# A change to a kernel

A Trainium2 kernel in raw Bass. Each change is traced through the code before it is run; then its result is given, and at the end why.

## The inputs

From the reference program:

~~~python
D_MODEL = 1024
BATCH = 1
SEQ = 512
DEPTH = 2
GRID_W = 64
CTX_LEN = 256
N_MIXERS = 2
N_CONV_LAYERS = (DEPTH + 1) // 2
N_ATTN_LAYERS = DEPTH // 2
CONV_WIDTH = 31
HEAD_DIM = 64
N_HEADS = D_MODEL // HEAD_DIM
N_KV_HEADS = N_HEADS // 4
GQA_GROUP = N_HEADS // N_KV_HEADS
QKV_DIM = (N_HEADS + 2 * N_KV_HEADS) * HEAD_DIM
WINDOW = 128
BLOCK = 128
ROPE_BASE = 10000.0
D_FF = 2816
FFN_CONV_WIDTH = 3
EPS = 1e-6
NEG = -1e30
DEPTH_2 = 1
MEM_LEN = 256
RMS_EPS = 1e-6
F_GROUPS = 8
F_GROUP_DIM = 64
F_WIDTH = F_GROUPS * F_GROUP_DIM
MLA_HEADS = 8
QK_NOPE_DIM = 64
QK_ROPE_DIM = 32
V_HEAD_DIM = 64
Q_LORA_RANK = 384
KV_LORA_RANK = 256
ROPE_THETA = 10000.0
Q_BLOCK = 128
MLA_OUT = MLA_HEADS * V_HEAD_DIM
MIX_WIDTH = F_WIDTH + MLA_OUT
IN_WIDTH = F_WIDTH + Q_LORA_RANK + KV_LORA_RANK + QK_ROPE_DIM
IN_SPLITS = (F_WIDTH, F_WIDTH + Q_LORA_RANK, F_WIDTH + Q_LORA_RANK + KV_LORA_RANK)
MEM_HEADS = 4
MEM_HEAD_DIM = D_MODEL // MEM_HEADS
N_EXPERTS = 16
CAPACITY_FACTOR = 2
def setup_inputs(seed=0):
    out = dict(first_inputs(seed))
    for name, value in second_inputs(seed + 1).items():
        if name != "x":
            out[name + "_2"] = value
    return out
def setup_inputs(seed=0):
    import zlib
    import numpy as np
    out = dict(_drawn_inputs(seed))
    spreads = {}
    factors = {'norm1_g': 3.033,
     'conv_b_pw1': 7.6,
     'conv_b_dw': 4.733,
     'conv_ln_g': 2.764,
     'conv_ln_b': 7.015,
     'conv_b_pw2': 5.133,
     'attn_sink': 64.0,
     'ffn_b_dw': 3.63,
     'g_mix_2': 4.56,
     'g_q_lat_2': 8.0,
     'g_kv_lat_2': 8.0,
     'g_mem_q_2': 8.0,
     'g_mem_kv_2': 8.0,
     'g_ffn_2': 4.058,
     'g_final_2': 8.017}
    for name, (base, spread) in spreads.items():
        noise = np.random.default_rng([zlib.crc32(name.encode()), seed]).standard_normal(out[name].shape)
        drawn = base * np.exp(spread * noise) if base else spread * noise
        out[name] = jnp.asarray(drawn.astype(out[name].dtype))
    for name, factor in factors.items():
        out[name] = (out[name] * factor).astype(out[name].dtype)
    return out
~~~

## The kernel

This version passes the check below. Parts that the changes do not touch are left out, as marked.

~~~python
import collections
import math
from contextlib import contextmanager
import numpy as np
import concourse.bass as bass
from concourse import mybir
F32 = mybir.dt.float32
F32R = mybir.dt.float32r
I32 = mybir.dt.int32
ACT = mybir.ActivationFunctionType
ALU = mybir.AluOpType
AX = mybir.AxisListType
P = 128
D = 1024
KD = D // P
HALF_K = KD // 2
LAT, CTX = 512, 256
# ... lines 18 to 30 left out
BLOCK = 128
# ... lines 32 to 69 left out
class Program:
# ... lines 71 to 87 left out
        self.top = nc.sbuf_usable_end // 64 * 64
        self.small = base
        self.small_end = base + 8192
        at = self.small_end
# ... lines 92 to 96 left out
        self.SPARE = self.at("RAWPARTS", [P, RAWS, SLOT], F32R, at)
# ... lines 98 to 108 left out
        self.IDENT = self.keep("IDENT", [P, P], F32)
# ... lines 110 to 115 left out
        self.PS = nc.alloc_psum_tensor("PS", [P, 4, 1024], F32)
# ... lines 117 to 119 left out
    def at(self, name, shape, dtype, offset):
        size = 4 * math.prod(shape[1:])
        assert offset % 32 == 0 and offset + size <= self.top, (name, offset, size, self.top)
        return self.nc.alloc_sbuf_tensor_at(name, shape, dtype, offset=offset)
# ... lines 124 to 131 left out
    def region(self, start, end):
        return Region(self, start, end)
# ... lines 134 to 153 left out
        self.prog, self.at_, self.end = prog, (start + 31) // 32 * 32, end
    def take(self, name, shape, dtype=F32):
        t = self.prog.at(f"{name}_{self.prog.stage_no}", shape, dtype, self.at_)
        self.at_ += (4 * math.prod(shape[1:]) + 31) // 32 * 32
        assert self.at_ <= self.end, (name, self.at_ - self.end)
        return t
def f32(ap):
    return ap.bitcast(F32)
# ... lines 162 to 194 left out
    at = g.base + s + SPLITS
# ... lines 196 to 207 left out
    at = g.base + s + SPLITS
# ... lines 209 to 227 left out
def multiply(prog, pe, g, i, s, xh, xl, segments, psum_free, before=0, ready=None):
# ... lines 229 to 242 left out
def multiply_all(prog, pe, g, xh, xl, segments, psum_free, ready, wait=lambda i, s: None, before=0):
# ... lines 244 to 265 left out
def multiply_first(prog, pe, g, xh, xl, segments, psum_free, ready, wait=lambda i, s: None, before=0):
# ... lines 267 to 282 left out
    prog.first_ring = prog.at("ADAW_0", [P, ADA_RING, 4 * 512], F32, prog.arena + 45536)
# ... lines 284 to 307 left out
LATER_RING = 3
# ... lines 309 to 314 left out
    def __init__(self, prog, first, end, ring, rows, products=None, turned_at=None, sem=None, landed=None, begun=0):
        self.prog, self.first, self.rounds, self.begun = prog, first, end - first, begun
        self.slots, self.rows = ring, rows
# ... lines 318 to 323 left out
        self.used, self.kept, self.turned = sem("ada_used"), sem("ada_kept"), sem("ada_turned")
# ... lines 325 to 350 left out
        at = 32 * (self.first + i)
# ... lines 352 to 365 left out
        prog = self.prog
# ... lines 367 to 390 left out
    at = 0
# ... lines 392 to 397 left out
    at = 0
# ... lines 399 to 403 left out
    for rows, _, cols, a, b in blocks(segments):
        last = pe.matmul(sums[rows, cols], prog.ONES[:, 0:32], x(a, b), start=start, stop=stop)
    return last
def spread_blocks(prog, pe, wide, narrow, segments):
    for rows, cols, _, a, b in blocks(segments):
        pick = prog.IDENT[:, rows.start:rows.start + 1].to_broadcast([P, P])
# ... lines 410 to 418 left out
    def __init__(self, prog, gain, shift, segments, reg=None):
        self.prog, self.gain, self.shift, self.segments = prog, gain, shift, segments
        self.tok = tok = segments[-1][1]
        self.out_hi, self.out_lo = prog.XNH, prog.XNL
        reg = reg or prog.region(prog.tmp, prog.top)
# ... lines 424 to 443 left out
        for to, of in narrow_parts(self.segments):
# ... lines 445 to 487 left out
        self.prog, self.sq, self.total = prog, squares, total
        prog.squares = total
# ... lines 490 to 504 left out
    reg = prog.region(prog.arena, prog.arena + 12 * tok)
# ... lines 506 to 535 left out
def conv_tap(prog, dve, steps, chunk, tap, others=0):
# ... lines 537 to 544 left out
def gated_convolution(prog, g, before):
    with prog.block("pw1") as block:
        before = before(prog.region(prog.arena, prog.arena + 26624))
        reg = prog.region(prog.arena, prog.top)
        V = prog.V = reg.take("V", [P, KD, VROOM])
        C = prog.C = reg.take("C", [P, DVE_CHUNKS, CLEN])
        prog.convolved = lambda k: C[:, k, :] if k < DVE_CHUNKS else V[:, k, 0:CLEN]
        sig = reg.take("SIG", [P, 2, TOK])
        rows = prog.at("ADAR_2", [P, 512], F32, prog.small_end + 24576)
# ... lines 554 to 564 left out
        ring = prog.at("ADAW_2", [P, LATER_RING, 4 * 512], F32, prog.small_end + 2 * 24576)
# ... lines 566 to 568 left out
        PS = prog.PS
# ... lines 570 to 751 left out
class LayerNormSilu:
    def __init__(self, prog):
        self.prog = prog
        reg = prog.region(prog.arena + 58464, prog.arena + 71392)
        self.tmp = reg.take("TMP", [P, 2, TOK])
        self.full = reg.take("FULL", [P, 2, TOK])
        reg = prog.region(prog.arena + 79584, prog.top)
        self.narrow = reg.take("NARROW", [P, 2, TOK // 4])
        rows = reg.take("ADAR", [P, 512])
# ... lines 761 to 771 left out
        for to, of in narrow_parts(BOTH):
# ... lines 773 to 782 left out
        for to, of in narrow_parts(BOTH):
# ... lines 784 to 945 left out
def conv_ffn(prog, ups, downs, layer, segments, gate, before, follow=None, totals=None):
# ... lines 947 to 949 left out
        reg = prog.region(prog.arena, prog.tmp)
# ... lines 951 to 955 left out
        per = ups[0].n + downs[0].n
        def first(grp, down):
            return per * grp + (ups[0].n if down else 0)
        after = follow and follow(psum_free, 2 * per)
# ... lines 960 to 1105 left out
def window_qkv(prog, g, before):
    with prog.block("qkv") as block:
        reg = prog.region(prog.arena, prog.top)
# ... lines 1109 to 1113 left out
        prog.MASKS = reg.take("MASKS", [P, 2, 5 * BLOCK])
# ... lines 1115 to 1117 left out
        behind = prog.region(late.at_, late.end)
        ring = late.take("ADAW", [P, LATER_RING, 4 * 512])
        rows = late.take("ADAR", [P, 512])
        part, turned = norm.sq[:, :, 0:LAT], norm.scaled[:, :, 0:LAT]
        PS = prog.PS
# ... lines 1123 to 1131 left out
        tiles = [KT[:, k, 0:LAT] for k in range(2)] + [QT[:, k, :] for k in range(KD)]
# ... lines 1133 to 1249 left out
def window_attention(prog, reg, psum_free, kept, loaded, roped, sined, ada):
    NB = LAT // BLOCK
    STEPS = HEADS // 2 * NB
    BUFS, AT = 3, 8
    T = reg.take("T", [P, BUFS, 2, AT + 5 * BLOCK])
    PT = reg.take("PT", [P, 2, 5, 2, BLOCK])
    stats = reg.take("STATS", [P, BUFS, 2, 4])
    nsink = reg.take("NSINK", [P, HEADS])
    PS = prog.PS
# ... lines 1259 to 1300 left out
        for h, rows in enumerate(halves):
            pe.matmul(PS[:, h, CTX:2 * CTX], prog.QT[rows, t, b * BLOCK:(b + 1) * BLOCK],
                      prog.KT[rows, t // 4, LAT:TOK], start=True, stop=True)
        for h, rows in enumerate(halves):
# ... lines 1305 to 1426 left out
EXPERTS, CAPACITY = 16, 64
# ... lines 1428 to 1430 left out
def mixing_input(prog, w_in, q_up, kv_up, psum_free, base):
    reg = prog.mix = prog.region(prog.arena, prog.top)
# ... lines 1433 to 1438 left out
    prog.mix_end = reg.at_
# ... lines 1440 to 1456 left out
    GROUP_DFT, RSTD = early.take("GROUPDFT", [P, 2, P]), early.take("RSTD", [P, LAT])
    sq = prog.region(prog.mix_end + 14 * LAT * 4, prog.top)
    SQX, SUMX = sq.take("SQX", [P, 2, 2, LAT]), sq.take("SUMX", [P, 2, LAT])
    WF = prog.region(prog.arena + 16384 + 8192 + 4096, prog.top).take("WF", [P, 4, P])
    xn = prog.region(prog.small_end + 24576, prog.small_end + 3 * 24576)
    PT, EO = xn.take("PTF", [P, 4, 2, 4 * P]), xn.take("EO", [P, 4, 2, 4 * P])
    QRAW, V = xn.take("QRAW", [P, 2, LAT]), xn.take("VF", [P, 2, LAT])
    PS = prog.PS
    upper = lambda slot: PS[:, slot, 512:1024]
    sums = upper(0)[:, 0:LAT // 2].rearrange("p (n t) -> p n t", n=2)
# ... lines 1467 to 1474 left out
    stats, first_root, second = prog.sem("stats"), prog.sem("first_root"), prog.sem("second")
# ... lines 1476 to 1484 left out
    def kept(v):
# ... lines 1486 to 1506 left out
    def chunk_on_scalar(act, k):
        if k == 0:
            act.wait_ge(gains, 1)
        act.wait_ge(psum_free, kept(k - KD))
# ... lines 1511 to 1514 left out
        act.activation(SQX[:, k % 2, 1, :], X[:, k, 0:LAT], ACT.Square, scale=final[:, k, :]).then_inc(x_squared, 1)
# ... lines 1516 to 1518 left out
    def low_and_sums(dve, k):
        dve.wait_ge(x_hi, k + 1)
        dve.scalar_tensor_tensor(XNL[:, k, 0:LAT], X[:, k, 0:LAT], prog.GAINS[:, k, :], f32(XNH[:, k, 0:LAT]),
                                 ALU.mult, ALU.subtract).then_inc(x_lo, 1)
        if k >= 1:
# ... lines 1524 to 1526 left out
            dve.tensor_tensor(SUMX[:], SQX[:, 0, :, :] if k == 1 else SUMX[:], SQX[:, k % 2, :, :], ALU.add).then_inc(x_summed, 1)
# ... lines 1528 to 1540 left out
    def on_tensor(pe):
# ... lines 1542 to 1562 left out
        def rotate(r):
            raw, _, v, bank = roped[r]
            pe.wait_ge(psum_free, kept(v))
# ... lines 1566 to 1577 left out
        def turn_values(p):
            pe.wait_ge(psum_free, kept(first_kv + 4 + p))
# ... lines 1580 to 1586 left out
        def sum_squares():
# ... lines 1588 to 1590 left out
            last.then_inc(stats, 1)
# ... lines 1592 to 1614 left out
        pe.wait_ge(psum_free, kept(first_q - 1))
# ... lines 1616 to 1631 left out
    def on_scalar(act):
# ... lines 1633 to 1638 left out
        def keep_fourier(f):
            act.wait_ge(f_made, f + 1)
            t, half = f // 2, f % 2
# ... lines 1642 to 1647 left out
        for v, (g, u) in enumerate(units_of):
# ... lines 1649 to 1651 left out
            if v == 0:
                act.wait_ge(stats, 1)
# ... lines 1654 to 1656 left out
            if v == 2:
                act.wait_ge(wide, 1)
                act.activation(RSTD[:], upper(1), ACT.Copy).then_inc(rstd_kept, 1)
            if v in (3, 4, 5):
                for k in range(2 * v - 6, min(2 * v - 4, 5)):
                    act.wait_ge(psum_free, kept(k))
                    act.activation(SQ[:, k, :], U[:, k, :], ACT.Square).then_inc(squared, 1)
            if v >= first_q:
                act.wait_ge(prog.unit_done, g.base + u + 1)
                act.wait_ge(psum_free, kept(v - 1))
# ... lines 1667 to 1691 left out
    def on_gpsimd(pool):
        pool.wait_ge(tables_done, 2)
        for r, (raw, _, v, _) in enumerate(roped):
            pool.wait_ge(psum_free, kept(v))
# ... lines 1696 to 1698 left out
    def on_vector(dve):
# ... lines 1700 to 1717 left out
        def scale_latents():
            dve.wait_ge(spread, 1)
            for k in range(6):
# ... lines 1721 to 1724 left out
                if k >= 1:
                    dve.wait_ge(hi, k)
                    dve.tensor_tensor(UL[:, k - 1, :], U[:, k - 1, :], f32(UH[:, k - 1, :]), ALU.subtract).then_inc(lo, 1)
# ... lines 1728 to 1762 left out
        def keep_input(v):
            to, by = dest(v)
            dve.wait_ge(prog.unit_done, w_in.base + v + 1)
            dve.scalar_tensor_tensor(to, PS[:, v % 4, 0:LAT], by, RSTD[:], ALU.mult, ALU.mult).then_inc(psum_free, 1)
# ... lines 1767 to 1805 left out
def latent_attention(prog):
    with prog.block("mla") as block:
        reg = prog.region(prog.mix_end, prog.top)
# ... lines 1809 to 1813 left out
        T, PT = (T0, T1), (PT0, PT1)
# ... lines 1815 to 1818 left out
        PS, Y = prog.PS, prog.Y
# ... lines 1820 to 1830 left out
        def rows(i):
# ... lines 1832 to 1917 left out
        def _(dve):
# ... lines 1919 to 1938 left out
            def keep_lo(g):
                for pair in range(2):
                    p = 2 * g + pair
                    dve.wait_ge(out_hi, p + 1)
                    dve.tensor_tensor(prog.XNL[:, 4 + p, 0:LAT], SCALED[:, pair, :], f32(prog.XNH[:, 4 + p, 0:LAT]),
                                      ALU.subtract).then_inc(out_lo, 1)
            minima(0)
            for c in range(4):
                dve.wait_ge(z_hi, c + 1)
                dve.tensor_tensor(prog.XNL[:, c, 0:LAT], (banks + outs)[c].rearrange("p (r m) -> p m r", r=4),
                                  f32(prog.XNH[:, c, 0:LAT]), ALU.subtract).then_inc(z_lo, 1)
# ... lines 1950 to 2002 left out
def memory_inputs(prog, gemms):
    with prog.block("mem_in") as block:
        reg = prog.region(prog.arena, prog.top)
        QM, KM = reg.take("QM", [P, KD, LAT]), reg.take("KM", [P, KD, CTX])
        VF, VT = reg.take("VF", [P, 2, CTX]), reg.take("VT", [P, KD, CTX // P, P])
        NB, RING, DIMS = LAT // BLOCK, 4, MEM_DIM // P
        STEPS = MEM_HEADS * NB
        T, PT, ZEROS = reg.take("T", [P, RING, CTX]), reg.take("PT", [P, 2, CTX]), reg.take("ZEROS", [P, CTX])
        stats = reg.take("STATS", [P, RING, 4])
        SQ, ACC, ROOT = reg.take("SQ", [P, KD, LAT]), reg.take("ACC", [P, LAT]), reg.take("ROOT", [P, LAT // 4])
        SQM, ACCM, ROOTM = reg.take("SQM", [P, KD, CTX]), reg.take("ACCM", [P, CTX]), reg.take("ROOTM", [P, CTX // 4])
        PS, XNH, XNL = prog.PS, prog.XNH, prog.XNL
        upper = lambda slot: PS[:, slot, 512:1024]
        sums, rstd, rstd_m = upper(0)[:, 0:P], upper(1), upper(2)[:, 0:CTX]
# ... lines 2017 to 2023 left out
        squared, gathered, summed, root = prog.sem("squared"), prog.sem("gathered"), prog.sem("summed"), prog.sem("root")
# ... lines 2025 to 2036 left out
        def kept(v):
# ... lines 2038 to 2043 left out
        def _(pe):
            def turn_values(u):
                pe.wait_ge(psum_free, kept(first[2] + u))
# ... lines 2047 to 2051 left out
            def scores(n):
                h, b = n // NB, n % NB
                if b == 0:
                    pe.wait_ge(psum_free, kept(first[3] + DIMS * h + 1))
# ... lines 2056 to 2070 left out
            def values(n):
                h, b = n // NB, n % NB
                if b == 0:
                    if h < 2:
                        pe.wait_ge(psum_free, kept(first[3] + KD - 3 + 2 * h))
# ... lines 2076 to 2085 left out
            for v, (n, g, u) in enumerate(units_of):
# ... lines 2087 to 2098 left out
                if v == first[1] + 1:
                    pe.wait_ge(gathered, KD - 1)
# ... lines 2101 to 2115 left out
        def _(act):
            def square_memory(k):
                act.activation(SQM[:, k, :], memory(prog.X, k), ACT.Square).then_inc(squared_m, 1)
            def exponentials(n):
                act.wait_ge(least, n + 1)
                act.activation(T[:, n % RING, :], T[:, n % RING, :], ACT.Exp, bias=stats[:, n % RING, 0:1], scale=-1.0,
                               accum_out=stats[:, n % RING, 1:2]).then_inc(exped, 1)
            prog.use_table_of(act, ACT.Sqrt)
            for v, (n, g, u) in enumerate(units_of):
# ... lines 2125 to 2137 left out
                if n == 0:
                    act.wait_ge(psum_free, kept(v))
# ... lines 2140 to 2142 left out
                act.wait_ge(psum_free, kept(v - 1))
# ... lines 2144 to 2168 left out
        def _(dve):
# ... lines 2170 to 2175 left out
            def minima(n):
# ... lines 2177 to 2179 left out
                dve.tensor_tensor_reduce(T[:, n % RING, :], upper(n % 2)[:, 0:CTX], ZEROS[:], 1.0, 3e38, ALU.add, ALU.min,
                                         stats[:, n % RING, 0:1]).then_inc(least, 1)
            def normalise(n):
                dve.wait_ge(exped, n + 1)
                dve.reciprocal(stats[:, n % RING, 2:3], stats[:, n % RING, 1:2]).then_inc(sums_inverted, 1)
                dve.wait_ge(sums_inverted, n + 1)
                dve.tensor_scalar(T[:, n % RING, :], T[:, n % RING, :], stats[:, n % RING, 2:3], None, ALU.mult).then_inc(normed, 1)
            def keep_lo(h):
                for d in range(DIMS):
                    dve.wait_ge(out_hi, DIMS * h + d + 1)
                    dve.tensor_tensor(XNL[:, DIMS * h + d, 0:LAT], out(h, d), f32(XNH[:, DIMS * h + d, 0:LAT]),
                                      ALU.subtract).then_inc(out_free, 1)
            def low(k):
                dve.wait_ge(hi, k + 1)
                dve.tensor_tensor(XNL[:, k, 0:LAT], SQ[:, k, :], f32(XNH[:, k, 0:LAT]), ALU.subtract).then_inc(lo, 1)
            for v, (n, g, u) in enumerate(units_of):
# ... lines 2196 to 2212 left out
                if 4 <= v < first[1]:
                    for k in (2 * v - 8, 2 * v - 7):
                        dve.wait_ge(hi_m, k + 1)
                        dve.tensor_tensor(memory(XNL, k), SQM[:, k, :], f32(memory(XNH, k)), ALU.subtract).then_inc(lo_m, 1)
# ... lines 2217 to 2233 left out
            for n in range(STEPS):
                if n + 1 < STEPS:
                    normalise(n + 1)
                if n + 2 < STEPS:
                    minima(n + 2)
# ... lines 2239 to 2251 stand in the diff
    return spots
def ring_slots(units):
    slots, before, use = [], [], []
    last, count = {}, collections.Counter()
    for g in range(units):
        if g < N_SLOTS:
            slot = FIRST_UNITS[g]
# ... lines 2259 to 2266 left out
class Moe:
    def __init__(self, prog):
        at = prog.small_end + 24576
        self.XS = prog.at("XS", [P, KEPT_ROWS, KD, CAPACITY], F32, at)
        half = GROUP * KD * CAPACITY * 4
        self.spare = at + 2 * half + 2 * UNIT * 4
        ring = prog.small_end + 3 * 24576
# ... lines 2274 to 2286 stand in the diff
        self.scratch_end = (prog.top - (EARLY - 1) * UNIT * 4) // 64 * 64
# ... lines 2288 to 2294 stand in the diff
        self.half += [lambda c: prog.X[:, 2 * c:2 * c + 2, LAT:TOK]]
        self.half += [lambda c, t=t: t[:, c * 512:(c + 1) * 512] for t in others]
        self.slots, self.before, self.use = ring_slots(UNITS)
def memory_output(prog, g):
    moe = prog.moe
    with prog.block("router") as block:
# ... lines 2301 to 2310 stand in the diff
        root, inverted, step = prog.sem("root"), prog.sem("inverted"), prog.sem("step")
        logitsT, logits_kept, logits = prog.sem("logitsT"), prog.sem("logits_kept"), prog.sem("logits")
        exped, probs, rows, rows_kept = (prog.sem(n) for n in ("exped", "probs", "rows", "rows_kept"))
        turned, scaled, hT_hi, hT_lo = (prog.sem(n) for n in ("turned", "scaled", "hT_hi", "hT_lo"))
        slots, slot_turned, gate_hi = (prog.sem(n) for n in ("slots", "sturned", "gate_hi"))
        PS, E = prog.PS, slice(0, EXPERTS)
        upper = lambda slot: PS[:, slot, 512:1024]
        gain = prog.prm3("g_ffn", 2)
        blocks_of = [(t, h) for t in range(NT) for h in range(2)]
        spot = lambda n: PS[:, 2 + n // 2 % 2, n % 2 * 512:n % 2 * 512 + 512]
        @block.sync
        def _(sp):
            sp.dma_start(moe.R[:], prog.dram["router"]).then_inc(landed, 16)
            sp.dma_start(moe.IOTA[:], prog.dram["iota"]).then_inc(landed, 16)
# ... lines 2325 to 2338 left out
        def _(pe):
# ... lines 2340 to 2372 left out
            last.then_inc(rows, 1)
# ... lines 2374 to 2382 left out
        def _(act):
            def keep_turned(n):
# ... lines 2385 to 2388 left out
                act.activation(T[:, n % 2, :], spot(n), ACT.Copy, scale=RSTD[:, t:t + 1]).then_inc(scaled, 1)
                act.wait_ge(scaled, n + 1)
                act.activation(HTH[:, t, h * 512:(h + 1) * 512], T[:, n % 2, :], ACT.Copy).then_inc(hT_hi, 1)
            prog.use_table_of(act, ACT.Sqrt)
            for u in range(g.n):
# ... lines 2394 to 2397 left out
                act.activation(SQX[:, u % 2, :], X[:, u, 0:LAT], ACT.Square).then_inc(squared, 1)
            act.wait_ge(logitsT, 1)
            act.activation(LT[E, :], PS[E, 0, 512:1024], ACT.Copy).then_inc(logits_kept, 1)
            act.wait_ge(meant, 1)
            act.activation(RSTD[:], upper(1)[:, 0:NT], ACT.Sqrt, bias=prog.EPSC[:, 0:1]).then_inc(root, 1)
            prog.use_table_of(act, ACT.Exp)
            act.wait_ge(step, 3)
            act.activation(L[:], L[:], ACT.Exp).then_inc(exped, 1)
            act.wait_ge(inverted, 1)
            keep_turned(0)
            act.wait_ge(rows, 1)
# ... lines 2409 to 2416 stand in the diff
        def _(pool):
            for n, (t, h) in enumerate(blocks_of):
                pool.wait_ge(hT_hi, n + 1)
                to = slice(h * 512, (h + 1) * 512)
                pool.tensor_tensor(HTL[:, t, to], T[:, n % 2, :], f32(HTH[:, t, to]), ALU.subtract).then_inc(hT_lo, 1)
        @block.vector
        def _(dve):
            steps = Steps(dve, step)
            def then(instruction):
                steps.did(instruction)
                steps.wait()
            def add_square(k):
                dve.wait_ge(squared, k + 1)
                if k >= 2:
                    dve.wait_ge(summed, k - 1)
                dve.tensor_tensor(SUMX[:], SQX[:, 0, :] if k == 1 else SUMX[:], SQX[:, k % 2, :], ALU.add).then_inc(summed, 1)
            dve.wait_ge(landed, 32)
            dve.tensor_tensor(RG[:, :, E], RG[:, :, E], gain[:, :, 0:1].to_broadcast([P, KD, EXPERTS]), ALU.mult).then_inc(gained, 1)
            for u in range(g.n):
                split_lo_ahead(prog, dve, g, u // 4, u % 4)
                dve.wait_ge(prog.unit_done, g.base + u + 1)
                dve.tensor_tensor(X[:, u, 0:LAT], PS[:, u % 4, 0:LAT], X[:, u, 0:LAT], ALU.add).then_inc(psum_free, 1)
# ... lines 2439 to 2442 left out
            dve.reciprocal(RSTD[:], RSTD[:]).then_inc(inverted, 1)
            dve.wait_ge(inverted, 1)
            dve.wait_ge(logits, 1)
            pl = PS[:, 0, 0:NT * EXPERTS].rearrange("p (t e) -> p t e", e=EXPERTS)
            wide = lambda s: s.unsqueeze(2).to_broadcast([P, NT, EXPERTS])
            then(dve.tensor_tensor(L[:], pl, wide(RSTD[:]), ALU.mult))
            then(dve.reduce_max(stats[:, 0, :], L[:], AX.X))
            then(dve.tensor_tensor(L[:], L[:], wide(stats[:, 0, :]), ALU.subtract))
            dve.wait_ge(exped, 1)
            then(dve.reduce_sum(stats[:, 0, :], L[:], AX.X))
            then(dve.reciprocal(stats[:, 1, :], stats[:, 0, :]))
            dve.tensor_tensor(L[:], L[:], wide(stats[:, 1, :]), ALU.mult).then_inc(probs, 1)
            dve.wait_ge(rows_kept, 1)
            for _ in range(CAPACITY // 8):
                then(dve.max(TOP[E, :], WORK[E, :]))
                then(dve.match_replace(WORK[E, :], TOP[E, :], WORK[E, :], -1.0))
# ... lines 2459 to 2467 stand in the diff
LAST_E = EXPERTS - 1
def first_up(e):
    return PART + ROUND * e
def first_gate(e):
    return 0 if e == 0 else 2 * PART + ROUND * (e - 1)
def first_down(e):
    return 3 * PART + ROUND * e if e < LAST_E else 2 * PART + ROUND * e
def load_unit(prog, sp, g):
    moe = prog.moe
    slot, src = moe.slots[g], prog.dram["experts"][g]
    if len(moe.whole[slot].shape) == 3:
        src = src.rearrange("p (a b) -> p a b", b=TOK - LAT)
    sp.dma_start(moe.whole[slot], src).then_inc(prog.expert_landed[slot], 16)
def experts(prog, last_gain, out):
    moe = prog.moe
    with prog.block("moe") as block:
        reg = prog.region(moe.scratch, moe.scratch_end)
# ... lines 2485 to 2494 stand in the diff
        rows_kept = [prog.sem("rows_kept_by_act"), prog.sem("rows_kept_by_dve")]
        bank = lambda n: prog.PS[:, n // 2, n % 2 * 512:n % 2 * 512 + 512]
        banks = lambda n: prog.PS[:, :, :].rearrange("p s (h t) -> p (s h) t", h=2)[:, n:n + 2, :]
        A_PS, B_PS, AT_PS, BT_PS, Y_PS = (bank(n) for n in (0, 7, 1, 2, 3))
        PAIRS_PS = (banks(4), banks(6), banks(4), banks(6))
        spots = gather_spots()
        G_PS = [bank(4)[:, 0:GROUP * CAPACITY], bank(5)[:, 0:GROUP * CAPACITY]]
        def rows_of(grp, k):
            return XS[:, grp % 2 * GROUP:(grp % 2 + 1) * GROUP, k, :], G_PS[k % 2].rearrange("p (e s) -> p e s", s=CAPACITY)
        done, hot, gated, ranked = prog.sem("done"), prog.sem("hot"), prog.sem("gated"), prog.sem("ranked")
# ... lines 2505 to 2507 left out
        ends = prog.region(prog.small_end + 24576, prog.small_end + 24576 + 16384)
# ... lines 2509 to 2519 left out
        def _(sp):
            for g in range(N_SLOTS, UNITS):
                sp.wait_ge(done, moe.before[g] + 1)
# ... lines 2523 to 2528 left out
        def _(pe):
            def unit(g, j, x, ps):
                slot = moe.slots[g]
                pe.wait_ge(prog.expert_landed[slot], 16 * moe.use[g])
# ... lines 2533 to 2538 left out
            def last_down(pair):
                slot = moe.slots[first_down(LAST_E) + pair]
                pe.wait_ge(prog.expert_landed[slot], 16 * moe.use[first_down(LAST_E) + pair])
                for k in range(KD):
                    for half in range(2):
                        at = 2 * k + half
                        last = pe.matmul(LAST_Y_PS[pair][64 * half:64 * half + 64, pair * P:(pair + 1) * P],
                                         HT[:, k % HALF_K, k // HALF_K, :],
                                         moe.half[slot](at // 4)[:, at % 4 * P:(at % 4 + 1) * P], start=(k == 0), stop=(k == KD - 1))
                last.then_inc(done, 1)
            def last_scatter(pair, e, y_hl, start, stop):
                for n, y in enumerate(y_hl):
                    for half in range(2):
                        rows = slice(64 * half, 64 * half + 64)
                        last = pe.matmul(LAST_PAIRS_PS[pair][:, half, :], y[rows, pair * P:(pair + 1) * P], ST[rows, e % 2, :],
# ... lines 2554 to 2563 stand in the diff
                if KD * grp + k >= 2:
                    pe.wait_ge(rows_kept[k % 2], (KD * grp + k) // 2)
# ... lines 2566 to 2572 stand in the diff
                for c in range(HALF_K):
                    last = pe.transpose(ps[:, c * P:(c + 1) * P], x[:, c * P:(c + 1) * P], prog.IDENT[:])
                last.then_inc(ready, 1)
            def scatter(e, pair):
# ... lines 2577 to 2581 left out
                for n, y in enumerate((YH, YL)):
                    for half in range(2):
                        rows = slice(64 * half, 64 * half + 64)
                        last = pe.matmul(PAIRS_PS[pair][:, half, :], y[rows, pair * P:(pair + 1) * P], ST[rows, e % 2, :],
# ... lines 2586 to 2635 left out
            pe.wait_ge(added, 4 * (LAST_E - 1))
            for j in range(PART):
                unit(first_up(LAST_E) + j, j, lambda k: XS[:, LAST_E % KEPT_ROWS, k, :], B_PS)
                if j == 1:
                    pe.wait_ge(a_kept, LAST_E + 1)
                    pe.wait_ge(gated, LAST_E)
                    turn(A, AT_PS, a_turned)
                if j == 2:
                    pe.wait_ge(silu, LAST_E + 1)
                    rank_rows(LAST_E)
            scatter(LAST_E - 1, 0)
            pe.wait_ge(b_kept, LAST_E + 1)
            pe.wait_ge(gated, LAST_E + 1)
            turn(B, BT_PS, b_turned)
            scatter(LAST_E - 1, 1)
            pe.wait_ge(hidden, LAST_E + 1)
# ... lines 2652 to 2655 left out
            for pair in range(4):
# ... lines 2657 to 2660 left out
                pe.wait_ge(y_lo, LAST_E + pair + 1)
                last_scatter(pair, LAST_E, (YH_LAST, YL_LAST), pair < 2, True).then_inc(scattered, 1)
# ... lines 2663 to 2667 left out
        def _(act):
            def keep_rows(grp, k):
                if k % 2 == 0:
                    act.wait_ge(gathered, KD * grp + k + 1)
# ... lines 2672 to 2680 left out
            act.activation(A[:], A_PS, ACT.Copy).then_inc(a_kept, 1)
            for e in range(EXPERTS):
                keep_here(e, range(0, 1))
                act.wait_ge(a_turned, e + 1)
                act.activation(SIL[:].rearrange("p c h s -> p (c h s)"), AT_PS, ACT.Silu).then_inc(silu, 1)
                keep_here(e, range(1, PART))
                act.wait_ge(done, first_up(e) + PART)
                act.activation(B[:], B_PS, ACT.Copy).then_inc(b_kept, 1)
                keep_here(e, range(PART, KD))
                if e < LAST_E:
                    act.wait_ge(done, first_gate(e + 1) + PART)
                    act.activation(A[:], A_PS, ACT.Copy).then_inc(a_kept, 1)
# ... lines 2693 to 2696 left out
                    act.activation(YH[:], Y_PS, ACT.Copy, scale=gate[:, e % 2:e % 2 + 1]).then_inc(y_hi, 1)
# ... lines 2698 to 2704 left out
            for pair in range(4):
                cols = slice(pair * P, (pair + 1) * P)
                act.wait_ge(done, first_down(LAST_E) + pair + 1)
                act.activation(YH_LAST[:, cols], LAST_Y_PS[pair][:, cols], ACT.Copy, scale=last_gate).then_inc(y_hi, 1)
# ... lines 2709 to 2714 left out
        @block.vector
        def _(dve):
            def add(e, pair):
                dve.wait_ge(scattered, 4 * e + pair + 1)
# ... lines 2719 to 2727 stand in the diff
            def keep_rows(grp, k):
                if k % 2 == 1:
                    dve.wait_ge(gathered, KD * grp + k + 1)
                    to, ps = rows_of(grp, k)
                    dve.tensor_scalar(to, ps, gain[:, k, 0:1], None, ALU.mult).then_inc(rows_kept[1], 1)
            def keep_here(e, js):
                for j in js:
                    if (e, j) in spots:
                        keep_rows(*spots[e, j])
            mark(0)
            for k in range(1, KD, 2):
                keep_rows(0, k)
            mark(1)
            def hide(e):
                dve.wait_ge(b_turned, e + 1)
                dve.wait_ge(silu, e + 1)
                dve.tensor_tensor(HT[:].rearrange("p c h s -> p (c h s)"), BT_PS, SIL[:].rearrange("p c h s -> p (c h s)"),
                                  ALU.mult).then_inc(hidden, 1)
            def slots_and_gate(e):
# ... lines 2747 to 2752 stand in the diff
                keep_here(e, range(PART + 1))
                hide(e)
                keep_here(e, range(PART + 1, KD))
                if e >= 1:
                    for pair in range(2):
                        add(e - 1, pair)
                slots_and_gate(e)
# ... lines 2760 to 2767 stand in the diff
                dve.wait_ge(scattered, ADDED + pair + 1)
                x = X[:, :, 0:LAT].rearrange("p (h c) t -> p c h t", h=2)[:, pair, :, :]
                dve.tensor_tensor(x, LAST_PAIRS_PS[pair], x, ALU.add).then_inc(added, 1)
            slots_and_gate(LAST_E)
            add(LAST_E - 1, 0)
            hide(LAST_E)
            add(LAST_E - 1, 1)
            for pair in range(4):
                cols = slice(pair * P, (pair + 1) * P)
                dve.wait_ge(y_hi, LAST_E + pair + 1)
                dve.scalar_tensor_tensor(YL_LAST[:, cols], LAST_Y_PS[pair][:, cols], last_gate, f32(YH_LAST[:, cols]),
                                         ALU.mult, ALU.subtract).then_inc(y_lo, 1)
# ... lines 2780 to 2789 left out
    prog = Program(nc, dram)
# ... lines 2791 to 2799 left out
    prog.moe = Moe(prog)
# ... lines 2801 to 2839 left out
    row, col = (t // 64).astype(np.float32), (t % 64).astype(np.float32)
# ... lines 2841 to 2865 left out
        for grp in range(2):
# ... lines 2867 to 2911 left out
    for grp in range(8):
# ... lines 2913 to 2940 left out
        at, n = PARAMS[name]
# ... lines 2942 to 2954 left out
~~~

## The check

Each version is built for the chip and then run in the instruction-level simulator with its race detector on. The run must end, and the outputs must be finite and agree with the reference within bounds. A version can fail by a data race, a semaphore race, a deadlock, NaN or inf, wrong values, a read of memory that it has not written, or a refusal by the build. The simulator fills memory that was never written with NaN and refuses most reads of bytes that still belong to an earlier tile.

## Change 1, to the kernel above

~~~diff
--- before.py
+++ after.py
@@ -2239,13 +2239,15 @@
                 if n % NB == 0 and n > 0:
                     keep_lo(n // NB - 1)
             keep_lo(MEM_HEADS - 1)
-EARLY, N_SLOTS = 8, 14
-STRIPS, SPARE, MARKS_END, ROWS_A, ROWS_B, OUTPUTS, NEXT_ROWS = range(EARLY - 1, N_SLOTS)
+EARLY, N_SLOTS = 8, 16
+STRIPS, SPARE, MARKS_END, ROWS_A, ROWS_B, OUTPUTS, NEXT_ROWS, HIDDEN, COPIES = range(EARLY - 1, N_SLOTS)
 ONE_USE = (STRIPS, OUTPUTS, NEXT_ROWS)
-FIRST_UNITS = list(range(EARLY - 1)) + [SPARE, MARKS_END, ROWS_A, ROWS_B, OUTPUTS, NEXT_ROWS, STRIPS]
+FIRST_UNITS = list(range(EARLY - 1)) + [SPARE, MARKS_END, ROWS_A, OUTPUTS, COPIES, HIDDEN, ROWS_B, NEXT_ROWS, STRIPS]
+RANK_ROWS, GATE_HI_ROWS, GATE_LO_ROWS = (slice(at, at + 16) for at in (64, 0, 32))
 UNIT = 2 * D
 GROUP, GROUPS = 4, EXPERTS // 4
 KEPT_ROWS = 2 * GROUP
+MARKS_AT = {GROUP - 1: 2, 2 * GROUP - 1: 3}
 def gather_spots():
     spots = {(GROUP * (grp - 1) + 3 * k // KD, 3 * k % KD): (grp, k) for grp in range(2, GROUPS) for k in range(KD)}
     spots.update({(1 + k // 4, 2 * (k % 4)): (1, k) for k in range(KD)})
@@ -2274,13 +2276,11 @@
         self.spare_end = ring - UNIT * 4
         self.HTH = prog.at("HTH", [P, LAT // P, D], F32R, ring)
         self.HTL = prog.at("HTL", [P, LAT // P, D], F32R, ring + 16384)
-        self.S = prog.at("SLOTS", [P, LAT // P, KEPT_ROWS * CAPACITY], F32R, ring + 32768)
+        self.S = prog.at("SLOTS", [P, LAT // P, GROUP * CAPACITY], F32R, ring + 32768)
         self.slots_at = ring + 32768
-        kept = prog.region(self.slots_at + 16384, prog.top)
-        self.RANKS = kept.take("RANKS", [P, LAT], F32R)
+        kept = prog.region(self.slots_at + 4096 + UNIT * 4, prog.top)
+        self.BY_EXPERT = kept.take("BYEXPERT", [P, LAT], F32R)
         self.PICK = kept.take("PICKR", [P, EXPERTS], F32R)
-        self.GATE_HI = kept.take("GATEHI", [P, LAT], F32R)
-        self.GATE_LO = kept.take("GATELO", [P, LAT], F32R)
         self.SLOT_T = kept.take("SLOTT", [P, LAT // P, EXPERTS])
         self.IOTA = kept.take("IOTA", [P, CAPACITY])
         self.scratch = kept.at_
@@ -2288,7 +2288,10 @@
         self.R = kept.take("R", [P, KD, P])
         self.unsplit = kept.at_
         early = [prog.at(f"RAWM{j}", [P, UNIT], F32, self.scratch_end + j * UNIT * 4) for j in range(EARLY - 1)]
-        spots = (ring - UNIT * 4, self.slots_at + 8192, at + 2 * half, at + 2 * half + UNIT * 4, self.scratch, at + half)
+        self.behind_copies = self.scratch + 16640 + UNIT * 4
+        spots = (ring - UNIT * 4, self.slots_at + 4096, at + 2 * half, at + 2 * half + UNIT * 4, self.scratch, at + half,
+                 self.spare, self.scratch + 16640)
+        self.unused_rows = at
         others = [prog.at(f"RAWM{SPARE + j}", [P, UNIT], F32, a) for j, a in enumerate(spots)]
         self.whole = [t[:] for t in early] + [prog.X[:, :, LAT:TOK]] + [t[:] for t in others]
         self.half = [lambda c, t=t: t[:, c * 512:(c + 1) * 512] for t in early]
@@ -2301,10 +2304,12 @@
         reg = prog.region(moe.unsplit, moe.scratch_end)
         NT = LAT // P
         X, HTH, HTL, RG = prog.X, moe.HTH, moe.HTL, moe.R
-        SQX, SUMX, T = reg.take("SQX", [P, 2, LAT]), reg.take("SUMX", [P, LAT]), reg.take("TURNED", [P, 2, 512])
-        L, stats, TOP = reg.take("L", [P, NT, EXPERTS]), reg.take("STATS", [P, 2, NT]), reg.take("TOP", [P, 8])
-        RSTD = reg.take("RSTD", [P, NT])
-        later = prog.region(moe.slots_at, moe.slots_at + 8192)
+        SQX, SUMX = reg.take("SQX", [P, 2, LAT]), reg.take("SUMX", [P, LAT])
+        T = reg.take("TURNED", [P, 2, 512])
+        behind = prog.region(moe.behind_copies, moe.scratch_end)
+        L, stats, TOP = behind.take("L", [P, NT, EXPERTS]), behind.take("STATS", [P, 2, NT]), behind.take("TOP", [P, 8])
+        RSTD = behind.take("RSTD", [P, NT])
+        later = prog.region(moe.unused_rows, moe.unused_rows + 8192)
         WORK, SEL, RANK, LT = (later.take(n, [P, LAT]) for n in ("WORK", "SEL", "RANK", "LT"))
         psum_free, landed, gained = prog.sem("psum_free"), prog.sem("landed"), prog.sem("gained")
         squared, summed, meant = prog.sem("squared"), prog.sem("summed"), prog.sem("meant")
@@ -2409,8 +2414,9 @@
             act.activation(WORK[E, :], PS[E, 1, 0:LAT], ACT.Copy).then_inc(rows_kept, 1)
             for n in range(1, len(blocks_of)):
                 keep_turned(n)
-            act.activation(moe.PICK[E, :], prog.IDENT[E, E], ACT.Copy)
-            act.activation(moe.GATE_HI[E, :], PS[E, 1, 0:LAT], ACT.Copy).then_inc(gate_hi, 1)
+            for rows_of in (RANK_ROWS, GATE_HI_ROWS, GATE_LO_ROWS):
+                act.activation(moe.PICK[rows_of, :], prog.IDENT[rows_of, rows_of], ACT.Copy)
+            act.activation(moe.BY_EXPERT[GATE_HI_ROWS, :], PS[E, 1, 0:LAT], ACT.Copy).then_inc(gate_hi, 1)
             act.wait_ge(slot_turned, 1)
             act.activation(moe.SLOT_T[:].rearrange("p a b -> p (a b)"), PS[:, 0, 0:NT * EXPERTS], ACT.Copy)
         @block.gpsimd
@@ -2459,9 +2465,9 @@
             then(dve.tensor_scalar(SEL[E, :], WORK[E, :], 0.0, None, ALU.is_lt))
             then(dve.tensor_tensor_scan(RANK[E, :], SEL[E, :], SEL[E, :], 0.0, ALU.add, ALU.max))
             dve.tensor_tensor(WORK[E, :], RANK[E, :], SEL[E, :], ALU.mult).then_inc(slots, 1)
-            dve.tensor_tensor(moe.RANKS[E, :], RANK[E, :], SEL[E, :], ALU.mult)
+            dve.tensor_tensor(moe.BY_EXPERT[RANK_ROWS, :], RANK[E, :], SEL[E, :], ALU.mult)
             dve.wait_ge(gate_hi, 1)
-            dve.tensor_tensor(moe.GATE_LO[E, :], PS[E, 1, 0:LAT], f32(moe.GATE_HI[E, :]), ALU.subtract)
+            dve.tensor_tensor(moe.BY_EXPERT[GATE_LO_ROWS, :], PS[E, 1, 0:LAT], f32(moe.BY_EXPERT[GATE_HI_ROWS, :]), ALU.subtract)
 PART = 4
 ROUND = 3 * PART
 UNITS = PART * 3 * EXPERTS
@@ -2485,10 +2491,9 @@
         YH, YL = reg.take("YH", [P, 512], F32R), reg.take("YL", [P, 512], F32R)
         ST = reg.take("ST", [P, 2, LAT], F32R)
         A, B = reg.take("A", [P, 512]), reg.take("B", [P, 512])
-        spare = prog.region(moe.spare, moe.spare_end)
-        HT = spare.take("HT", [P, HALF_K, 2, CAPACITY])
-        SIL = spare.take("SIL", [P, HALF_K, 2, CAPACITY])
-        prod, gate = spare.take("PROD", [P, LAT]), spare.take("GATE", [P, 2])
+        HT = reg.take("HT", [P, HALF_K, 2, CAPACITY])
+        SIL = reg.take("SIL", [P, HALF_K, 2, CAPACITY])
+        gate = reg.take("GATE", [P, 2])
         XS, X, NT = moe.XS, prog.X, LAT // P
         gain = prog.prm3("g_ffn", 2)
         one_hot, gathered = prog.sem("one_hot"), prog.sem("gathered")
@@ -2554,10 +2559,10 @@
                                          start=(start and n == 0), stop=(stop and n == 1))
                 return last
             def rank_rows(e):
-                pick = moe.PICK[0:EXPERTS, e:e + 1].to_broadcast([EXPERTS, P])
-                pe.matmul(AT_PS, pick, moe.RANKS[0:EXPERTS, :], start=True, stop=True)
-                pe.matmul(BT_PS, pick, moe.GATE_HI[0:EXPERTS, :], start=True, stop=False)
-                pe.matmul(BT_PS, pick, moe.GATE_LO[0:EXPERTS, :], start=False, stop=True).then_inc(ranked, 1)
+                pick = lambda rows: moe.PICK[rows, e:e + 1].to_broadcast([EXPERTS, P])
+                pe.matmul(AT_PS, pick(RANK_ROWS), moe.BY_EXPERT[RANK_ROWS, :], start=True, stop=True)
+                pe.matmul(BT_PS, pick(GATE_HI_ROWS), moe.BY_EXPERT[GATE_HI_ROWS, :], start=True, stop=False)
+                pe.matmul(BT_PS, pick(GATE_LO_ROWS), moe.BY_EXPERT[GATE_LO_ROWS, :], start=False, stop=True).then_inc(ranked, 1)
             def gather(grp, k):
                 if k < 2:
                     pe.wait_ge(one_hot, NT * (grp + 1))
@@ -2566,7 +2571,7 @@
                 for t in range(NT):
                     for n, src in enumerate((moe.HTH, moe.HTL)):
                         last = pe.matmul(G_PS[k % 2], src[:, t, k * P:(k + 1) * P],
-                                         moe.S[:, t, grp % 2 * GROUP * CAPACITY:(grp % 2 + 1) * GROUP * CAPACITY],
+                                         moe.S[:, t, :],
                                          start=(t == 0 and n == 0), stop=(t == NT - 1 and n == 1))
                 last.then_inc(gathered, 1)
             def turn(x, ps, ready):
@@ -2719,9 +2724,10 @@
                 x = X[:, :, 0:LAT].rearrange("p (h c) t -> p c h t", h=2)[:, pair, :, :]
                 dve.tensor_tensor(x, PAIRS_PS[pair], x, ALU.add).then_inc(added, 1)
             def mark(grp):
+                if grp >= 1:
+                    dve.wait_ge(gathered, KD * grp)
                 for t in range(NT):
-                    cols = slice(grp % 2 * GROUP * CAPACITY, (grp % 2 + 1) * GROUP * CAPACITY)
-                    dve.tensor_tensor(moe.S[:, t, cols].rearrange("p (e s) -> p e s", s=CAPACITY),
+                    dve.tensor_tensor(moe.S[:, t, :].rearrange("p (e s) -> p e s", s=CAPACITY),
                                       moe.IOTA[:].unsqueeze(1).to_broadcast([P, GROUP, CAPACITY]),
                                       moe.SLOT_T[:, t, grp * GROUP:(grp + 1) * GROUP].unsqueeze(2).to_broadcast([P, GROUP, CAPACITY]),
                                       ALU.is_equal).then_inc(one_hot, 1)
@@ -2747,6 +2753,7 @@
                 dve.wait_ge(ranked, e + 1)
                 dve.tensor_scalar(ST[:, e % 2, :], AT_PS, prog.prm("slot"), None, ALU.is_equal).then_inc(hot, 1)
                 dve.wait_ge(hot, e + 1)
+                prod = B if e < LAST_E else A
                 dve.tensor_tensor_reduce(prod[:], f32(ST[:, e % 2, :]), BT_PS, 1.0, 0.0, ALU.mult, ALU.add,
                                          gate[:, e % 2:e % 2 + 1]).then_inc(gated, 1)
             for e in range(LAST_E):
@@ -2760,8 +2767,8 @@
                 if e >= 1:
                     for pair in range(2, 4):
                         add(e - 1, pair)
-                if e % GROUP == GROUP - 1 and e // GROUP + 2 < GROUPS:
-                    mark(e // GROUP + 2)
+                if e in MARKS_AT:
+                    mark(MARKS_AT[e])
                 dve.wait_ge(y_hi, e + 1)
                 dve.scalar_tensor_tensor(YL[:], Y_PS, gate[:, e % 2:e % 2 + 1], f32(YH[:]), ALU.mult, ALU.subtract).then_inc(y_lo, 1)
             def last_add(pair):
~~~

### Trace

**1. The hunks, in order.**
- `N_SLOTS` goes 14→16 with slots `HIDDEN` and `COPIES`. `FIRST_UNITS` is reordered. New row ranges are `RANK_ROWS` 64:80, `GATE_HI_ROWS` 0:16, `GATE_LO_ROWS` 32:48.
- `MARKS_AT = {3: 2, 7: 3}`.
- `S` shrinks to 256 columns. `RANKS`, `GATE_HI`, `GATE_LO` merge into `BY_EXPERT`.
- `MARKS_END` moves to `slots_at + 4096`. `HIDDEN` is at `spare`, `COPIES` at `scratch + 16640`.
- Router: `L`, `stats`, `TOP`, `RSTD` go behind `COPIES`; `WORK`, `SEL`, `RANK`, `LT` go to `unused_rows`.
- ScalarE writes `PICK` in three row ranges and `BY_EXPERT[0:16]`.
- VectorE writes `BY_EXPERT[64:80]` and `[32:48]`.
- Experts: `HT`, `SIL`, `gate` come from `reg`; `prod` is dropped.
- `rank_rows` reads rows 64, 0, 32 into `AT_PS` (bank 1) and `BT_PS` (bank 2).
- `gather` and `mark` use all of `S`; `mark` waits on `gathered`.
- `prod` becomes `B`, or `A` for expert 15.
- `mark` is triggered from `MARKS_AT`.

**2. Do the new slots overlap anything printed?**
With `at = small_end + 24576` and `half = 8192`: `XS` covers at..at+16384, `ROWS_A` +16384, `ROWS_B` +24576, `HIDDEN` +32768..+40960, `SPARE` +40960..+49152 = `ring`. `HT`, `SIL`, `prod` and `gate` have left `spare`, so `HIDDEN` has it alone.
`S` is 4·256·4 = 4096 bytes. `MARKS_END` covers slots_at+4096..+12288, where `kept` begins. `kept` takes 2048+64+256+256 = 2624, so `scratch` = slots_at+14912, which is 8192 lower than before.
In `experts`, `reg` holds YH 2048, YL 2048, ST 4096, A 2048, B 2048, HT 2048, SIL 2048, gate 32: 16416 bytes, 224 below `COPIES`. In the router, R 4096, SQX 4096, SUMX 2048 and T 4096 end at 14336.
`behind` takes 256+32+32+32 = 352 bytes and ends at scratch+25184. The value of `top` is not printed, so the total against `scratch_end` cannot be formed. The printed ranges are disjoint.

**3. One-use slots under the new order.**
Units are gate 0 = 0–3, up 0 = 4–7, gate 1 = 8–11, down 0 = 12–15.
`OUTPUTS` (scratch..+8192, over YH, YL, ST) moves from unit 11 to unit 10, one unit earlier than before.
`NEXT_ROWS` (the `XS` rows of group 1) moves from unit 12 to unit 14. Those rows are first written by `keep_rows(1, 0)` at spot (1, 0), after `wait_ge(gathered, 9)`. The Trainium skill, TensorE: Matmul & The Clock Gate, states that matmuls start and end in program order, so a gather issued after unit 14 covers it. The TensorE loop that places this gather is left out.
The lines that load the first 16 units, and their waits, are also left out.

**4. `WORK`…`LT` at `unused_rows`.**
They cover at..at+8192, which is `XS` group 0. `XS` is written only in the next block.
`LT` is written after `act.wait_ge(logitsT, 1)`. `WORK` is written after `act.wait_ge(rows, 1)` and read after `rows_kept`. `SEL` and `RANK` are written through `then(...)` before their reads. Each name has its writer before its first reader. What else occupies these bytes during the product is allocated in lines left out.

**5. Single-buffered `S`.**
Can `mark` overwrite columns that a gather still reads?
- `mark(0)` has no wait; `gather(0, 0)` waits `one_hot ≥ 4`.
- `mark(1)` waits `gathered ≥ 8`, which `keep_rows(0, 7)` has already awaited. Group 1 gathers at e = 1, 2 and waits `one_hot ≥ 8`.
- `mark(2)` at e = 3 waits 16. Group 2 spots are (4,0), (4,3), (4,6), (5,1), (5,4), (5,7), (6,2), (6,5).
- `mark(3)` at e = 7 waits 24, reached at e = 6. Group 3 gathers at e = 8–10.

The old condition also fired at e = 3 and 7 only. Each awaited count comes from gathers at an earlier expert, so no cycle forms. `dve.wait_ge(gathered, KD * grp)` closes the write-after-read.

**6. `prod` in `B` or `A`.**
For e < 15, `hide(e)` waits `b_turned ≥ e + 1` before `slots_and_gate(e)`, so the transpose has finished reading `B`.
The next ScalarE write of `B` waits `done ≥ first_up(e+1) + 4`. For e = 14, `pe.wait_ge(gated, LAST_E)` stands at j = 1, ahead of units 2 and 3, which orders that write. For smaller e the TensorE lines are left out.
For e = 15, the write to `A` follows `ranked ≥ 16`, then `silu ≥ 16`, then `a_turned ≥ 16` going backwards along the chain, and `if e < LAST_E` stops further ScalarE writes of `A`. That access is ordered.

**7. Router writes at shifted partitions.**
`PICK[64:80]` and `IDENT[64:80, 64:80]` share partitions and give a 16×16 identity; the same holds at 0 and 32. All starts are multiples of 32.
`RANK[E]` and `SEL[E]` both start in quadrant 0, and only the output starts at 64.
The low part has one PSUM input and one SBUF input, both at partition 0, after `dve.wait_ge(gate_hi, 1)`.
ScalarE writes rows 0:16 while VectorE writes rows 64:80 and 32:48, which are disjoint. `rank_rows` reads only these written rows.

**8. `rank_rows(0)`.**
```
pe.matmul(BT_PS, pick(GATE_HI_ROWS), moe.BY_EXPERT[GATE_HI_ROWS, :], start=True, stop=False)
pe.matmul(BT_PS, pick(GATE_LO_ROWS), moe.BY_EXPERT[GATE_LO_ROWS, :], start=False, stop=True)
```
Each matmul has K = 16, M = 128, N = 512.
The row tile follows the partition at which the operands start. The three matmuls therefore sit at row tiles 64, 0 and 32. Before the change all three started at partition 0.
The first writes bank 1 alone. The second and third both write all 128 partitions and all 512 columns of bank 2.
Does program order keep those two apart? By the TensorE page cited in step 3, matmuls in distinct row groups run concurrently, starting a few nanoseconds apart. Ordered starts and ends do not make their writes disjoint in time.
The Trainium skill, PSUM — Partial Sum Buffer, states that different row tiles must not access one bank at the same time, that software has to synchronise them, and that two such writes of one tiling mode into one bank × quadrant raise the collision error at four or more columns.
No `then_inc` stands on the second matmul and no wait stands before the third; only `ranked` is raised at the end.
The unchanged `scatter` sends rows 0:64 and 64:128 to `PAIRS_PS[pair][:, half, :]`, two different banks, and accumulates `YH` and `YL` within one row range. The new pair has no such separation. It is an unsynchronised pair of writes to bank 2, repeated for each of the 16 experts.

**9. The merged `gate`, `HT`, `SIL`.**
Shapes and semaphores are unchanged, and their bytes (scratch+12288..+16416) lie above `OUTPUTS` and below `COPIES`. The router's `T` shares scratch+12288..+14336, but in the earlier block.

**10. Weighing.**
Steps 2 to 7 and 9 close on printed lines, apart from the first loads, the middle TensorE loop, the upper space bound and what else occupies the bytes at `unused_rows`, which are left out and carry no verdict.
Step 8 is a fault on the printed lines. It does not depend on the schedule, because the two matmuls are adjacent on every trip, and it is first met at `rank_rows(0)`. The operands themselves are legal for TensorE, so a refusal by the build ranks below it. The forecast is a PSUM bank conflict on `BT_PS` between row tiles 0 and 32.

Verdict before the run: it fails with a data race (chance of passing: 27 in 100).

### Result

The version failed with a data race.

~~~text
PsumBankConflict: PSUM bank conflict (core 0): PE WRITE(PS) and the earlier PE WRITE(PS) both use PSUM bank 2, partitions 0-31, and nothing orders them: the earlier instruction is PE instruction #10206 and engine PE is only synchronized with PE instructions through #10196. PSUM collision: two Tensor Engine matmuls from different row tiles (stationary operands at SBUF partitions 0 and 32, tiling mode 32x128) write the same PSUM bank quadrant (partitions 0-127 and 0-127) without ordering. The PE array runs different row tiles of one tiling mode concurrently; on trn2 this is NRT error 1004 (PSUM_COLLISION) at 4 or more fp32 columns per matmul and silently wrong sums at 1-2 columns.
Prior Instruction I-17890 :  PE Matmult out=[dt.float32@PS_set+1024:[[4096, 128], [1, 512]]] in=[dt.float32r@BYEXPERT_0_87_set:[[512, 16], [1, 512]], dt.float32r@PICKR_0_88_set:[[16, 16], [0, 128]]] start_tensor_calc=True stop_tensor_calc=False tile_size=(32, 128) tile_position=(0, 0) 
Current Instruction I-17891 :  PE Matmult out=[dt.float32@PS_set+1024:[[4096, 128], [1, 512]]] in=[dt.float32r@BYEXPERT_0_87_set+16384:[[512, 16], [1, 512]], dt.float32r@PICKR_0_88_set+512:[[16, 16], [0, 128]]] start_tensor_calc=False stop_tensor_calc=True tile_size=(32, 128) tile_position=(32, 0)  update:S[ranked_10]++1
~~~

## Trying a fix

Step 8 found this. Prior I-17890 (PE #10206) is the `GATE_HI_ROWS` matmul at tile (0, 0), current I-17891 the `GATE_LO_ROWS` one at (32, 0), both on bank 2; the `#10196` bound shows no wait between them. A completion wait keeps the merged rows.

~~~diff
--- before.py
+++ after.py
@@ -2508,4 +2508,5 @@
             return XS[:, grp % 2 * GROUP:(grp % 2 + 1) * GROUP, k, :], G_PS[k % 2].rearrange("p (e s) -> p e s", s=CAPACITY)
         done, hot, gated, ranked = prog.sem("done"), prog.sem("hot"), prog.sem("gated"), prog.sem("ranked")
+        gate_hi_ranked = prog.sem("gate_hi_ranked")
         a_kept, b_kept, a_turned, b_turned = (prog.sem(n) for n in ("a_kept", "b_kept", "a_turned", "b_turned"))
         silu, hidden, y_hi, y_lo = (prog.sem(n) for n in ("silu", "hidden", "y_hi", "y_lo"))
@@ -2562,5 +2563,6 @@
                 pick = lambda rows: moe.PICK[rows, e:e + 1].to_broadcast([EXPERTS, P])
                 pe.matmul(AT_PS, pick(RANK_ROWS), moe.BY_EXPERT[RANK_ROWS, :], start=True, stop=True)
-                pe.matmul(BT_PS, pick(GATE_HI_ROWS), moe.BY_EXPERT[GATE_HI_ROWS, :], start=True, stop=False)
+                pe.matmul(BT_PS, pick(GATE_HI_ROWS), moe.BY_EXPERT[GATE_HI_ROWS, :], start=True, stop=False).then_inc(gate_hi_ranked, 1)
+                pe.wait_ge(gate_hi_ranked, e + 1)
                 pe.matmul(BT_PS, pick(GATE_LO_ROWS), moe.BY_EXPERT[GATE_LO_ROWS, :], start=False, stop=True).then_inc(ranked, 1)
             def gather(grp, k):
~~~

The high matmul raises `gate_hi_ranked` on completion, once per expert, and TensorE awaits `e + 1` before the low one, so the bank 2 writes are ordered. The wait needs only an already issued matmul, so it adds no cycle. One more semaphore is used; the total is not printed. The remaining risk is a fault hidden behind this one, likely in the reordered first loads or in the reuse of `B`. A pass is likely. Chance of passing: 82 in 100.

The patched version passed the check.

The run confirms that the wait on `gate_hi_ranked` orders the two writes of bank 2, and that no further fault appears in the simulator; the patched version was not run on a chip. It is a cure, since the low matmul now starts only after the high one has completed. It takes one more semaphore. The merged rows and the rest of the change stay.

## Why change 1 failed

The rule that decides the case stands in the message and in the Trainium skill, PSUM — Partial Sum Buffer: different row tiles of one tiling mode must not write one bank × quadrant without synchronisation. In the original kernel both gate matmuls read partitions `0:EXPERTS`, a single row tile, so program order was enough. The rank matmul, at partition 64, writes bank 1, so it needs no such wait.

A chip would be harmed too: at 512 columns the message and that page both give error 1004 (not run on a chip here).

The trace in hindsight. Step 8 decided it, with the right cause. The patched version leaves the slot order, the layout, the single-buffered `S` and `prod` as they were, and it passes. This settles the doubts that rested on left-out lines: in the build, the bound against `scratch_end` (step 2); and, for the simulator only, the first loads and the gather's place (step 3), other users of `unused_rows` (step 4), and the writes of `B` for smaller e (step 6). The trace named no second fault, and the run showed none.

To carry over. When operands of matmuls are packed into one SBUF tensor at different start partitions, list the row tile and the PSUM bank of each neighbouring matmul. Two different row tiles of one tiling mode that write one bank × quadrant need a wait for the first one's completion or an explicit drain before the second, or separate banks. The pair also disappears when both operands start in the same row tile, or when one matmul's contraction spans both ranges and every row between them is written and adds nothing.
